# A change to a kernel

A Trainium2 kernel in raw Bass. Each change is traced through the code before it is run; then its result is given, and at the end why.

## The inputs

From the reference program:

~~~python
D_MODEL = 1024
BATCH = 1
SEQ = 1024
DEPTH = 1
HEAD_DIM = 64
POOL_WINDOWS = (2, 4, 8, 16)
POOL_GROUP_DIM = D_MODEL // 16
POOL_DIM = len(POOL_WINDOWS) * POOL_GROUP_DIM
ATTN_GROUPS = ((128, 1), (512, 4), (2048, 16))
N_ATTN_HEADS = (D_MODEL - POOL_DIM) // HEAD_DIM
HEADS_PER_GROUP = N_ATTN_HEADS // len(ATTN_GROUPS)
ATTN_DIM = N_ATTN_HEADS * HEAD_DIM
D_MIX = POOL_DIM + ATTN_DIM
D_IN = POOL_DIM + 3 * ATTN_DIM
D_FF = 64 * int(math.ceil(8 * D_MODEL / (3 * 64)))
RMS_EPS = 1e-6
kernel_name = "hymba_pool_dilated_alibi_macaron"
_drawn_inputs = setup_inputs
def setup_inputs(seed: int = 0) -> dict:
    key = jax.random.key(seed)
    ks = jax.random.split(key, 20)
    f32 = jnp.float32
    def nrm(k, shape, fan_in):
        return jax.random.normal(k, shape, f32) * (fan_in ** -0.5)
    def gain(k, n):
        return 1.0 + 0.02 * jax.random.normal(k, (DEPTH, n), f32)
    return {
        "x": jax.random.normal(ks[0], (BATCH, SEQ, D_MODEL), f32),
        "g_ffn1_pre": gain(ks[1], D_MODEL),
        "w1_gate": nrm(ks[2], (DEPTH, D_MODEL, D_FF), D_MODEL),
        "w1_up": nrm(ks[3], (DEPTH, D_MODEL, D_FF), D_MODEL),
        "w1_down": nrm(ks[4], (DEPTH, D_FF, D_MODEL), D_FF),
        "g_ffn1_post": gain(ks[5], D_MODEL),
        "g_mix_pre": gain(ks[6], D_MODEL),
        "w_in": nrm(ks[7], (DEPTH, D_MODEL, D_IN), D_MODEL),
        "w_pool_lin": nrm(ks[8], (DEPTH, len(POOL_WINDOWS), POOL_GROUP_DIM, POOL_GROUP_DIM), POOL_GROUP_DIM),
        "pool_scale": gain(ks[9], POOL_DIM),
        "w_out": nrm(ks[10], (DEPTH, D_MIX, D_MODEL), D_MIX),
        "g_mix_post": gain(ks[11], D_MODEL),
        "g_ffn2_pre": gain(ks[12], D_MODEL),
        "w2_gate": nrm(ks[13], (DEPTH, D_MODEL, D_FF), D_MODEL),
        "w2_up": nrm(ks[14], (DEPTH, D_MODEL, D_FF), D_MODEL),
        "w2_down": nrm(ks[15], (DEPTH, D_FF, D_MODEL), D_FF),
        "g_ffn2_post": gain(ks[16], D_MODEL),
    }
def setup_inputs(seed=0):
    import zlib
    import numpy as np
    out = dict(_drawn_inputs(seed))
    spreads = {}
    factors = {'g_ffn1_pre': 3.802,
     'g_ffn1_post': 5.631,
     'g_mix_pre': 3.698,
     'pool_scale': 12.003,
     'g_mix_post': 11.96,
     'g_ffn2_pre': 20.5,
     'g_ffn2_post': 36.563}
    for name, (base, spread) in spreads.items():
        noise = np.random.default_rng([zlib.crc32(name.encode()), seed]).standard_normal(out[name].shape)
        drawn = base * np.exp(spread * noise) if base else spread * noise
        out[name] = __import__('jax').numpy.asarray(drawn.astype(out[name].dtype))
    for name, factor in factors.items():
        out[name] = (out[name] * factor).astype(out[name].dtype)
    return out
~~~

## The kernel

This version passes the check below. Parts that the changes do not touch are left out, as marked.

~~~python
from contextlib import ExitStack
import numpy as np
import concourse.bass as bass
from concourse import mybir
F32 = mybir.dt.float32
F32R = mybir.dt.float32r
ALU = mybir.AluOpType
ACT = mybir.ActivationFunctionType
AX = mybir.AxisListType
P = 128
SEQ, D = 1024, 1024
HALF = SEQ // 2
HT = HALF // P
DT = D // P
# ... lines 15 to 18 left out
HEAD = 64
NGROUP, HPG = 3, 4
POOL_DIM = D // 4
POOL_WINDOWS = (2, 4, 8, 16)
DILATION = (1, 4, 16)
N_HEADS = NGROUP * HPG
SIDE = 64
RMS_EPS = 1e-6
QK_SCALE = HEAD ** -0.5
MASKED = 1e30
NT = SEQ // P
NTILES = NGROUP * NT
PAD = max(POOL_WINDOWS) // 2
# ... lines 32 to 34 left out
RAW_SLOTS, SPLIT_SLOTS = 4, 2
# ... lines 36 to 38 left out
IN_UNITS = (POOL_DIM + 3 * N_HEADS * HEAD) // P
OUT_UNITS = DT
# ... lines 41 to 45 left out
IN_U0 = [_starts[4], _starts[5]]
OUT_U0 = _starts[6]
# ... lines 48 to 53 left out
LO_CREDIT, USED_CREDIT, H_CREDIT, Z_CREDIT = RAW_SLOTS, SPLIT_SLOTS, 2, 2
ACC_ORDER = (2, 3, 0, 1)
_groups = [2 + 6 * a + 2 * g + e for g in range(NGROUP) for a in range(3) for e in range(2)]
IN_COLS = [_groups + [0, 1], [0, 1] + _groups]
STEPS = NTILES + 3
SCHEDULE = {
# ... lines 60 to 67 left out
    (13, "mid"): [("step", 9)], (13, "end"): [("step", 10)],
    (14, "mid"): [("v", 8)], (14, "end"): [("v", 9)],
    (15, "mid"): [("v", 10)], (15, "end"): [("v", 11), ("step", 11)],
    (16, "mid"): [("step", 12)], (16, "end"): [("step", 13)],
    (17, "mid"): [("step", 14)], (17, "end"): [("step", 15)],
# ... lines 73 to 86 stand in the diff
    u = u0 + k
    if isinstance(t, int):
        t, u = 0, u + BLOCK * t
    tails = sum(1 for v in TAIL_UNITS if v <= u and v % RAW_SLOTS == u % RAW_SLOTS)
# ... lines 91 to 107 left out
def layer_program(nc, io, out, xs1, xs2):
    ctx = ExitStack()
    with ctx:
        def sb(name, shape, dt=F32):
            return ctx.enter_context(nc.sbuf_tensor(name, shape, dt))
        def sem(name):
            return ctx.enter_context(nc.semaphore(name))
        raw = sb("raw", [P, RAW_SLOTS, D])
        w_hi = sb("w_hi", [P, SPLIT_SLOTS, D], F32R)
        w_lo = sb("w_lo", [P, SPLIT_SLOTS, D], F32R)
        with ExitStack() as first:
            y = first.enter_context(nc.sbuf_tensor("y", [P, HT, D], F32))
        with ExitStack() as second:
            u_pad = second.enter_context(nc.sbuf_tensor("u_pad", [P, 2, PAD + SEQ], F32))
            probsT = second.enter_context(nc.sbuf_tensor("probsT", [P, 2, 2, HPG * P], F32))
        sb("region_y", [P, 2 * (PAD + SEQ) + 2 * SEQ])
        with ExitStack() as first:
            x_tile = first.enter_context(nc.sbuf_tensor("x_tile", [P, D], F32))
            xn = first.enter_context(nc.sbuf_tensor("xn", [P, D], F32))
        with ExitStack() as second:
            probs = second.enter_context(nc.sbuf_tensor("probs", [P, 2, HPG, 2 * P], F32))
        sb("region_x", [P, 2 * D])
        with ExitStack() as first:
            g_post = first.enter_context(nc.sbuf_tensor("g_post", [P, D], F32))
            g_pre = first.enter_context(nc.sbuf_tensor("g_pre", [P, D], F32))
        with ExitStack() as second:
            wins = [second.enter_context(nc.sbuf_tensor(f"win{n}", [P, PAD + SEQ], F32)) for n in (0, 1)]
# ... lines 135 to 138 left out
        pool_scale = sb("pool_scale", [P, 2])
        neg_half = sb("neg_half", [P, 1])
        ss1, ms1, r1, ss2, ms2, r2 = (sb(n, [P, HT]) for n in ("ss1", "ms1", "r1", "ss2", "ms2", "r2"))
# ... lines 142 to 144 left out
        nat = sb("nat", [P, 2, NGROUP, NT * HPG])
        m_all = sb("m_all", [P, NT * HPG])
        den_sum = sb("den_sum", [P, NT * HPG])
        with ExitStack() as first:
            x_hi, x_lo = [None, None], [None, None]
            for n in (0, 1):
                x_hi[n] = first.enter_context(nc.sbuf_tensor(f"x_hi{n}", [P, DT, HALF], F32R))
                x_lo[n] = first.enter_context(nc.sbuf_tensor(f"x_lo{n}", [P, DT, HALF], F32R))
        with ExitStack() as second:
# ... lines 154 to 159 stand in the diff
            hs_hi = first.enter_context(nc.sbuf_tensor("hs_hi", [P, SPLIT_SLOTS, HALF], F32R))
            hs_lo = first.enter_context(nc.sbuf_tensor("hs_lo", [P, SPLIT_SLOTS, HALF], F32R))
            sil = first.enter_context(nc.sbuf_tensor("sil", [P, 2, HALF], F32))
            y_b = first.enter_context(nc.sbuf_tensor("y_b", [P, HT, D], F32))
        with ExitStack() as second:
            qk = second.enter_context(nc.sbuf_tensor("qk", [P, 12, SEQ], F32))
            vT = second.enter_context(nc.sbuf_tensor("vT", [P, 6, SEQ], F32))
        with ExitStack() as third:
            mixT = third.enter_context(nc.sbuf_tensor("mixT", [P, DT, SEQ], F32))
# ... lines 169 to 172 left out
        ps = ctx.enter_context(nc.psum_tensor("ps", [P, 8, 512], F32))
        junk = ps[:, 6:8, :].rearrange("p a b -> p (a b)")
        w_loaded = [sem(f"w_loaded{n}") for n in range(RAW_SLOTS)]
        hi_done = sem("hi_done")
        lo_done = sem("lo_done")
        used = sem("used")
# ... lines 179 to 197 left out
        x_in = sem("x_in")
        xnew_done = sem("xnew_done")
        x_out = sem("x_out")
        sq2_done = sem("sq2_done")
# ... lines 202 to 208 left out
        tr_done = sem("tr_done")
        tr_act = sem("tr_act")
# ... lines 211 to 213 left out
        smax_done = sem("smax_done")
        exp_done = sem("exp_done")
        pT_done = sem("pT_done")
        pT_act = sem("pT_act")
        pT_dve = sem("pT_dve")
        pv_done = sem("pv_done")
        o_done = sem("o_done")
        stat_step = sem("stat_step")
# ... lines 222 to 231 stand in the diff
                eng.wait_ge(s, n)
        x_in_dram = io["x"]
        JOBS = [
# ... lines 235 to 246 stand in the diff
        def copy_v(copy, b):
            bank = ps[:, TR_BANK[b], :]
            if 4 <= b < 8:
                c = b - 4
                n = 2 if c < 3 else 1
                copy(b, v_mid[:, 2 * c:2 * c + n, :].rearrange("p a b -> p (a b)"), bank[:, 0:n * HPG * HEAD])
            else:
# ... lines 254 to 260 stand in the diff
            copy(b, *own_half(rows_[:, g - 1, 0, :], ps[0:HPG, TR_BANK[b], :], g, c))
        def copy_o(copy, b):
            g, w, c = (b - TR_O) // 4, (b - TR_O) // 2 % 2, (b - TR_O) % 2
            copy(b, natural(mixT[:, 2 + 2 * g + w, :], g, c), as_permuted(ps[:, TR_BANK[b], :], g))
# ... lines 265 to 270 stand in the diff
            o = o_all[:, g * NT:(g + 1) * NT, :].rearrange("p n (h e) -> p (n h) e", e=HEAD)
            c = coef[:, g * NT * HPG:(g + 1) * NT * HPG].rearrange("p (a o) -> p a o", o=1)
            return eng.tensor_tensor(o, o, c.to_broadcast([P, NT * HPG, HEAD]), ALU.mult)
        block = ctx.enter_context(nc.Block())
        @block.sync
        def _(sp):
            def load(u0, t, k, dst_cols, src):
                sp.wait_ge(lo_done, t * BLOCK + (u0 + k - RAW_SLOTS + 1 + LO_CREDIT))
                slot = (u0 + k) % RAW_SLOTS
                for cols, s in zip(dst_cols, src):
                    sp.dma_start(cols(raw[:, slot, :]), s).then_inc(w_loaded[slot], 16)
# ... lines 282 to 285 left out
            def gate_up(p, u0):
# ... lines 287 to 289 left out
                first = 1 if u0 == 0 else 0
# ... lines 291 to 328 left out
            for p in (2, 3):
                gate_up(2, GU_U0[p])
                rows(io["w2_down"], DOWN_U0[p], DOWN_UNITS, TAIL)
            for i in range(HT):
                sp.wait_ge(*((last_pool, 1) if i == 1 else (last_dve, (1, 0, 2, 3)[i])))
                sp.dma_start(out[HALF + i * P:HALF + (i + 1) * P, :], y[:, i, :]).then_inc(last_out, 16)
            sp.wait_ge(last_out, 16 * HT)
# ... lines 336 to 342 stand in the diff
                w = act.activation(w_hi[:, s, :], raw[:, (u0 + k) % RAW_SLOTS, :], ACT.Copy)
# ... lines 344 to 350 stand in the diff
                    act.wait_ge(y_act, job["need"])
                    act.wait_ge(y_dve, job["need"])
                else:
                    act.wait_ge(y_act, job["y0"] + i + 1)
                    act.wait_ge(y_dve, job["y0"] + i + 1)
                if "Q0" not in job:
                    act.wait_ge(z_done, i + job["P0"])
                act.activation(junk, job["y"][:, bass.ds(i, 1), :].rearrange("p a b -> p (a b)"), ACT.Square,
                               accum_out=ss1[:, 0:1]).then_inc(sq1_done, 1)
            def sq2(i, job, junk=junk, c=0):
                if c == 0:
# ... lines 362 to 372 stand in the diff
                    a = act.activation(x_hi[job["half"]][at], src, ACT.Copy)
                a.then_inc(xhi_done, 1)
            def silu(u0, t, k, f0, j_par, rows_in=slice(0, P), rows_out=slice(0, P)):
                act.wait_ge(used, t * BLOCK + (u0 + k + 1 + USED_CREDIT))
                act.wait_ge(h_done, t * 2 + (f0 + k // 2 - 1 + H_CREDIT))
                act.activation(sil[rows_out, j_par, :], ps[rows_in, 2 * j_par, :], ACT.Silu).then_inc(sil_done, 1)
            def gate_up(p, side=None):
# ... lines 380 to 395 left out
                T = FT // 2
# ... lines 397 to 420 left out
            def project_in(hf, side):
                u0 = IN_U0[hf]
                for l in range(IN_UNITS):
# ... lines 424 to 445 left out
                    else:
                        g, a, e = (col - 2) // 2 % 3, (col - 2) // 6, col % 2
                        if a == 0:
                            scale = QK_SCALE
                        dst = vT[:, 2 * g + e, :] if a == 2 else qk[:, 6 * a + 2 * g + e, :]
                        dst, src = own_half(dst, src, g, hf)
# ... lines 452 to 454 left out
            def tr_copy(b, dst, src):
                act.wait_ge(tr_done, b + 1)
                act.activation(dst, src, ACT.Copy).then_inc(tr_act, 1)
            def exps(n):
                act.wait_ge(smax_done, n + 1)
                nk = P if n >= 2 * NT else 2 * P
                for h in range(HPG):
                    a = act.activation(probs[:, n % 2, h, 0:nk], probs[:, n % 2, h, 0:nk], ACT.Exp,
                                       bias=m_neg[:, n * HPG + h:n * HPG + h + 1],
                                       accum_out=den[:, n * HPG + h:n * HPG + h + 1])
                a.then_inc(exp_done, 1)
            def items(todo):
                for what, n in todo:
                    if what == "step":
                        if 0 <= n - 2 < 2 * NT:
                            act.wait_ge(pT_done, n - 1)
# ... lines 471 to 514 stand in the diff
                        if n == base + 1:
                            sq2(i, JOBS[4], junk_sb)
                        if n == base + 3:
                            x_hi_part(i, JOBS[4], 6)
            def last_tiles():
                for i in range(HT):
                    if i < HT - 1:
                        act.wait_ge(y_fin, FIN0_FFN[3] + i + 1)
                    else:
                        act.wait_ge(used, UNITS + USED_CREDIT)
                    if i >= 2:
                        act.wait_ge(sq1_done, JOBS[6]["P0"] + HT + i - 1)
                    act.activation((g_pre, xn)[i % 2][:, :], ps[:, 2 * i:2 * i + 2, :].rearrange("p a b -> p (a b)"),
                                   ACT.Square, accum_out=ss1[:, i:i + 1]).then_inc(sq1_done, 1)
            for i in range(HT):
                bank = i % 2 * 2
# ... lines 531 to 550 left out
            act.wait_ge(xlo_done, JOBS[5]["Q0"])
            gate_up(2, JOBS[5])
            down(2, GU_U0[3])
            gate_up(3, JOBS[6])
            down(3, None)
            last_tiles()
        @block.vector
# ... lines 558 to 589 stand in the diff
                for at, src in x_parts(i, job, bank):
                    a = dve.tensor_tensor(x_lo[job["half"]][at], src, x_hi[job["half"]][at].bitcast(F32), ALU.subtract)
                a.then_inc(xlo_done, 1)
            def times_up(u0, t, k, f0, j_par, dst, rows=slice(0, P), bank=None):
                dve.wait_ge(used, t * BLOCK + (u0 + k + 1 + USED_CREDIT))
                dve.wait_ge(sil_done, t * 2 + (f0 + k // 2 + 1))
                dve.tensor_tensor(dst, ps[rows, 2 * j_par + 1 if bank is None else bank, :], sil[rows, j_par, :],
                                  ALU.mult).then_inc(h_done, 1)
            def gate_up(p, side):
                u0, f0 = GU_U0[p], NFT * p
                def blk(t, side):
                    for k in range(BLOCK):
                        split(u0, t, k + 2)
                        if k % 2 == 1:
                            dst = h_all[:, bass.ds(t * 2 + k // 2, 1), :].rearrange("p a b -> p (a b)")
# ... lines 605 to 616 left out
                T = FT // 2
# ... lines 618 to 667 left out
            def maxima(n):
# ... lines 669 to 679 left out
                dve.tensor_reduce(m_neg[:, n * HPG:(n + 1) * HPG], probs[:, n % 2, :, 0:nk], AX.X, ALU.max,
                                  negate=True).then_inc(smax_done, 1)
            def items(todo):
                for what, n in todo:
                    if what == "step":
                        if 0 <= n - 2 < NTILES:
                            dve.wait_ge(pT_done, n - 1)
                            c = 1 if n - 2 < 2 * NT else 0
                            dve.tensor_copy(probsT[:, n % 2, c, :], ps[:, 4 + c, :]).then_inc(pT_dve, 1)
                        if 0 <= n - 3 < NTILES:
                            dve.wait_ge(pv_done, n - 2)
# ... lines 691 to 702 stand in the diff
                    ins.then_inc(stat_step, 1)
                def all_steps():
                    dve.wait_ge(stat_step, steps[0])
                step(dve.tensor_copy(nat[:, 0, 0, :], m_neg[:, 0:NT * HPG]))
                dve.wait_ge(exp_done, NT)
                step(dve.tensor_copy(nat[:, 1, 0, :], den[:, 0:NT * HPG]))
                dve.wait_ge(tr_done, TR_NAT + 1)
                back = ps[:, TR_BANK[TR_NAT], 0:4 * NT * HPG].rearrange("p (g s n) -> p g s n", g=2, s=2)
                for t in (0, 1):
                    a = dve.tensor_copy(nat[:, t, 1:3, :], back[:, :, t, :])
                    step(a) if t == 0 else a.then_inc(tr_dve, 1)
# ... lines 714 to 716 left out
                all_steps()
                step(dve.tensor_tensor(m_all[:, :], m_all[:, :], nat[:, 0, 2, :], ALU.min))
                all_steps()
                def each(ap):
# ... lines 721 to 726 stand in the diff
                step(dve.tensor_tensor(den_sum[:, :], nat[:, 1, 0, :], nat[:, 1, 1, :], ALU.add))
                all_steps()
                step(dve.tensor_tensor(den_sum[:, :], den_sum[:, :], nat[:, 1, 2, :], ALU.add))
                all_steps()
                step(dve.reciprocal(m_all[:, :], den_sum[:, :]))
                all_steps()
                dve.tensor_tensor(nat[:, 0, :, :], nat[:, 0, :, :], each(m_all[:, :]), ALU.mult).then_inc(coef_done, 1)
                dve.wait_ge(coef_done, 1)
                dve.tensor_copy(coef[:, 0:NT * HPG], nat[:, 0, 0, :]).then_inc(coef_done, 1)
                for b in range(TR_ROWS, TR_COEF):
# ... lines 737 to 767 stand in the diff
            def last_tiles():
                dve.wait_ge(x_last_in, 16)
                for i in range(HT):
                    dve.wait_ge(z_done, JOBS[6]["P0"] + HT + i + 1)
# ... lines 772 to 774 left out
                    if i != 1:
                        dve.wait_ge(last_scaled, i + 1)
                        dve.tensor_tensor(y[:, i, :], y[:, i, :], y_b[:, i, :], ALU.add).then_inc(last_dve, 1)
            dve.wait_ge(g_in, 16)
            first = JOBS[0]
# ... lines 780 to 804 left out
        def _(pool):
# ... lines 806 to 808 left out
            def rstd(ss, ms, r, ms_done, n, half, c=0):
                f = 4.0 if half else 1.0
                c = slice(c, c + 1)
                pool.tensor_scalar(ms[:, c], ss[:, c], f / D, f * RMS_EPS, ALU.mult, ALU.add).then_inc(ms_done, 1)
                pool.wait_ge(ms_done, n + 1)
                return pool.tensor_tensor(r[:, c], ms[:, c], neg_half[:, :], ALU.pow)
            def tile(i, job):
# ... lines 816 to 834 stand in the diff
                    pool.dma_start(g_post[:, :], io[post].to_broadcast([P, D])).then_inc(g_in, 16)
                if pre:
                    pool.dma_start(g_pre[:, :], io[pre].to_broadcast([P, D])).then_inc(g_in, 16)
            def job(n):
                pool.wait_ge(g_in, G_COUNT[n])
                for i in range(HT):
                    tile(i, JOBS[n])
            def pooling():
                n = [0]
                def step(ins):
# ... lines 845 to 850 left out
                for tt in range(2):
                    src, dst = u_pad[:, tt, :], wins[0][:, :]
                    for lvl in range(2 * tt + 2):
# ... lines 854 to 857 left out
                        if lvl >= 2 * tt:
                            rows = slice(lvl % 2 * HEAD, (lvl % 2 + 1) * HEAD)
# ... lines 860 to 865 left out
                        src, dst = dst, wins[(lvl + 1) % 2][:, :]
                assert n[0] == POOL_STEPS
            def pool_weights():
# ... lines 869 to 871 left out
                for n in range(len(POOL_WINDOWS)):
                    a = (n % 2) * HEAD
                    pool.dma_start(sel_w[a:a + HEAD, n // 2, a:a + HEAD], io["w_pool_lin"][n]).then_inc(w_pool_in, 16)
            gains(None, "g_ffn1_pre")
            for i in range(HT):
                pool.wait_ge(sq2_done, i + 1)
                rstd(ss2, ms2, r2, ms2_done, i, False, i).then_inc(r2_done, 1)
            pool.wait_ge(xn_done, HT)
            for n in (1, 2, 3):
                if n == 2:
                    gains("g_ffn1_post", "g_mix_pre")
                job(n)
            pool_weights()
# ... lines 885 to 899 stand in the diff
            for i in range(HT):
                n = JOBS[6]["P0"] + HT + i
                pool.wait_ge(sq1_done, n + 1)
                rstd(ss1, ms1, r1, ms1_done, n, True, i).then_inc(z_done, 1)
                if i == 2:
                    pool.wait_ge(x_last_in, 16)
                    pool.wait_ge(last_scaled, 2)
                    pool.tensor_tensor(y[:, 1, :], y[:, 1, :], y_b[:, 1, :], ALU.add).then_inc(last_pool, 1)
        @block.tensor
        def _(pe):
            pe.sem_inc(used, USED_CREDIT)
# ... lines 911 to 913 left out
            def weights_by_x(u0, t, k, half, bank, mid=()):
                s = split_ready(u0, t, k)
                hi = w_hi[:, s, :].rearrange("p (a f) -> p a f", a=DT)
                lo = w_lo[:, s, :].rearrange("p (a f) -> p a f", a=DT)
                for a in range(DT):
# ... lines 919 to 922 left out
                    mm = pe.matmul(ps[:, bank, :], lo[:, a, :], x_hi[half][:, a, :], start=False, stop=(a == DT - 1))
                mm.then_inc(used, 1)
            def transposes(i, job, bank=4, src=xn, earlier=1):
                n = i + job["Q0"]
                pe.wait_ge(xn_done, n + 1)
                wait(pe, xlo_done, n + 1 - earlier)
                for a in range(DT):
                    mm = pe.transpose(ps[:, bank + a // 4, a % 4 * P:(a % 4 + 1) * P], src[:, a * P:(a + 1) * P],
                                      ident[:, :])
                mm.then_inc(xT_done, 1)
# ... lines 933 to 935 left out
            def gate_up(p, half, side, d):
# ... lines 937 to 947 left out
                pe.wait_ge(xlo_done, side["Q0"] if "Q0" in side else 24)
                with pe.Fori(0, HT) as t:
                    for k in range(BLOCK):
                        unit(t, k, side)
                with pe.Fori(HT, FT // 2) as t:
                    for k in range(BLOCK):
# ... lines 954 to 971 stand in the diff
            def down(p):
                u0 = DOWN_U0[p]
                def left(i):
                    if i == 0:
# ... lines 976 to 981 left out
                T = DOWN_UNITS // BLOCK
# ... lines 983 to 1006 left out
            def tr_bank(b):
                before = [a for a in range(b) if TR_BANK[a] == TR_BANK[b]]
                if before:
                    tr_copied(pe, before[-1])
                return TR_BANK[b]
# ... lines 1012 to 1058 left out
            def turn(n):
# ... lines 1060 to 1069 left out
                for c in range(len(vs)):
                    for h in range(HPG):
                        mm = pe.transpose(ps[:, 4 + c, h * P:(h + 1) * P], probs[:, n % 2, h, c * P:(c + 1) * P],
                                          ident[:, :])
                mm.then_inc(pT_done, 1)
            def values(n):
                vs = window(n)[1]
                pe.wait_ge(pT_dve, n + 1)
                pe.wait_ge(pT_act, min(n + 1, 2 * NT))
                tr_copied(pe, (7, 11, 15)[n // NT])
                tr_copied(pe, (6, 10, 14)[n // NT])
                if n >= 1:
                    pe.wait_ge(o_done, n)
                for h in range(HPG):
                    for c, v in enumerate(vs):
                        o = h * HEAD
                        mm = pe.matmul(ps[:, 6, o:o + HEAD], probsT[:, n % 2, c, h * P:(h + 1) * P],
# ... lines 1087 to 1096 stand in the diff
                    mm = pe.transpose(ps[0:HPG, bank, T * P:(T + 1) * P], (m_neg, den)[s][:, n:n + HPG], ident[:, :])
                mm.then_inc(tr_done, 1)
            def items(todo):
                for what, n in todo:
                    if what == "v":
# ... lines 1102 to 1129 stand in the diff
                            n = ((g * 2 + s) * NT + j) * HPG
# ... lines 1131 to 1140 stand in the diff
                    mm.then_inc(tr_done, 1)
                for b in range(TR_ROWS, TR_COEF):
                    tr_copied(pe, b)
                bank = tr_bank(TR_COEF)
                for g in range(2):
                    for T in range(NT):
                        n = (g * NT + T) * HPG
# ... lines 1148 to 1179 stand in the diff
            gate_up(0, 0, JOBS[1], None)
            down(0)
            gate_up(1, 1, JOBS[2], Y0_FFN[0])
# ... lines 1183 to 1189 stand in the diff
            gate_up(3, 1, JOBS[6], Y0_FFN[2])
            down(3)
def constants():
    q, k2, k1 = np.arange(P)[:, None], np.arange(2 * P)[None, :], np.arange(P)[None, :]
    parts = []
# ... lines 1195 to 1199 left out
    for lvl, w in enumerate(POOL_WINDOWS):
        rows, tt = slice(lvl % 2 * HEAD, (lvl % 2 + 1) * HEAD), lvl // 2
# ... lines 1202 to 1222 left out
    xs1 = nc.dram_tensor("xs1_dram", (SEQ, D), F32).ap()
    xs2 = nc.dram_tensor("xs2_dram", (SEQ, D), F32).ap()
# ... lines 1225 to 1227 left out
~~~

## The check

Each version is built for the chip and then run in the instruction-level simulator with its race detector on. The run must end, and the outputs must be finite and agree with the reference within bounds. A version can fail by a data race, a semaphore race, a deadlock, NaN or inf, wrong values, a read of memory that it has not written, or a refusal by the build. The simulator fills memory that was never written with NaN and refuses most reads of bytes that still belong to an earlier tile.

## Change 1, to the kernel above

~~~diff
--- before.py
+++ after.py
@@ -73,14 +73,16 @@
     (18, "end"): [("step", 16)],
     (19, "mid"): [("step", 17)], (19, "end"): [("step", 18)],
 }
-AFTER_IN = [("v", 12), ("v", 13), ("v", 14), ("v", 15), ("step", 19), ("step", 20), ("stat", 16), ("step", 21),
-            ("stat", 17), ("step", 22), ("stat", 18), ("step", 23), ("stat", 19)]\
-    + [("step", m) for m in range(24, STEPS)]
-TR_STAT1, TR_STAT2, TR_NAT, TR_ROWS, TR_COEF, TR_O, TR_END = 16, 20, 24, 25, 29, 30, 42
-TR_BANK = [4 + b % 4 for b in range(8)] + [7] * 4 + [7, 0, 1, 7] + [7] * 4 + [0, 1, 2, 3] + [0] + [1, 2, 3, 0] + [1]\
-    + [(2, 3, 0, 1)[b % 4] for b in range(12)]
-TR_ON_ACT = [b % 2 == 0 for b in range(TR_NAT)] + [False] + [True, False, True, False] + [False]\
-    + [b % 2 == 0 for b in range(12)]
+AFTER_IN = [("v", 12), ("v", 13), ("v", 14), ("v", 15), ("step", 19), ("stat", 16), ("step", 20), ("stat", 17),
+            ("stat", 18), ("step", 21), ("stat", 19), ("pool", 20), ("step", 22), ("pool", 21), ("step", 23),
+            ("pool", 22), ("step", 24), ("pool", 23), ("stat", 24), ("stat", 25), ("stat", 26), ("stat", 27),
+            ("step", 25), ("nat", 28), ("out", 0), ("step", 26)]
+OUT_AFTER = [[2, 3], [4], [5]]
+TR_STAT1, TR_POOL, TR_STAT2, TR_NAT, TR_ROWS, TR_COEF, TR_O, TR_END = 16, 20, 24, 28, 29, 33, 34, 46
+TR_BANK = [4 + b % 4 for b in range(8)] + [7] * 4 + [7, 0, 1, 7] + [7] * 8 + [0, 1, 2, 3] + [7] + [6, 7, 6, 7] + [6]\
+    + [7, 6] * 6
+TR_ON_ACT = [b % 2 == 0 for b in range(TR_POOL)] + [True] * 4 + [b % 2 == 0 for b in range(TR_STAT2, TR_NAT)]\
+    + [False] + [True, False, True, False] + [False] + [b % 2 == 0 for b in range(TR_O, TR_END)]
 def s_banks(n):
     return 0 if n >= 19 and n % 2 else 2
 def loaded_count(u0, t, k):
@@ -154,6 +156,9 @@
             v_nat = second.enter_context(nc.sbuf_tensor("v_nat", [P, NGROUP, NT, HPG * HEAD], F32))
             v_mid = second.enter_context(nc.sbuf_tensor("v_mid", [P, NT - 1, HPG * HEAD], F32))
             sel_w = second.enter_context(nc.sbuf_tensor("sel_w", [P, 2, P], F32))
+            x_rows = second.enter_context(nc.sbuf_tensor("x_rows", [P, HT, D], F32))
+            xn_out = second.enter_context(nc.sbuf_tensor("xn_out", [P, D], F32))
+            hs_out = [second.enter_context(nc.sbuf_tensor(n, [P, SPLIT_SLOTS, 3 * P], F32R)) for n in ("mhi", "mlo")]
         sb("region1", [P, 2 * 2 * DT * HALF])
         with ExitStack() as first:
             h_all = first.enter_context(nc.sbuf_tensor("h_all", [P, NFT, HALF], F32))
@@ -222,10 +227,7 @@
         stat_exp = sem("stat_exp")
         coef_done = sem("coef_done")
         scaled = sem("scaled")
-        scaled_dve = sem("scaled_dve")
         pool_step = sem("pool_step")
-        pool_lin = sem("pool_lin")
-        mix_pool = sem("mix_pool")
         zeroed = sem("zeroed")
         def wait(eng, s, n):
             if not isinstance(n, int) or n > 0:
@@ -235,12 +237,12 @@
             dict(half=0, y=y, Q0=0), dict(half=1, y=y, Q0=4),
             dict(half=0, y=y, src=x_in_dram, dst=xs1, y0=0, need=4, P0=0, Q0=8),
             dict(half=1, y=y, src=x_in_dram, dst=xs1, y0=4, need=8, P0=4, Q0=12),
-            dict(half=0, y=y, src=xs1, dst=xs2, y0=8, P0=8, Q0=16),
+            dict(half=0, y=y, src=xs1, dst=xs2, y0=8, P0=8, Q0=16, rows=x_rows, xn=xn_out),
             dict(half=1, y=y_b, src=xs1, dst=xs2, y0=12, need=16, P0=12, Q0=20),
             dict(half=0, y=y, src=xs2, dst=out, y0=16, need=20, P0=16),
         ]
         G_COUNT = [16, 16, 48, 48, 80, 80, 96]
-        OUT_SIDE = {8: 0, 11: 1, 14: 2, 17: 3}
+        OUT_SIDE = {7: 0, 10: 1, 13: 2, 16: 3}
         def tr_copied(eng, b):
             on_act = TR_ON_ACT[b]
             eng.wait_ge(tr_act if on_act else tr_dve, sum(1 for a in TR_ON_ACT[:b + 1] if a == on_act))
@@ -254,7 +256,7 @@
                 g, c = (0, b) if b < 4 else ((b - 4) // 4, b % 4)
                 copy(b, v_nat[:, g, 2 * c:2 * c + 2, :].rearrange("p a b -> p (a b)"), bank)
         def copy_stat(copy, b):
-            g, s, c = 1 + (b - TR_STAT1) // 4, b // 2 % 2, b % 2
+            g, s, c = 1 if b < TR_POOL else 2, b // 2 % 2, b % 2
             copy(b, natural(rows_[:, g - 1, s, :], g, c), as_permuted(ps[0:HPG, TR_BANK[b], :], g))
         def copy_coef_rows(copy, b):
             g, c = 1 + (b - TR_ROWS) // 2, (b - TR_ROWS) % 2
@@ -265,6 +267,12 @@
         def x_parts(i, job, bank):
             return [((slice(None), slice(4 * b, 4 * b + 4), bass.ds(i * P, P)),
                      ps[:, bank + b, :].rearrange("p (a c) -> p a c", a=4)) for b in (0, 1)]
+        def x_at(i, job):
+            if "rows" in job:
+                return job["rows"][:, i, :]
+            if "src" in job:
+                return x_tile[:, :]
+            return y[:, bass.ds(i, 1), :].rearrange("p a b -> p (a b)")
         def mix_y(i):
             return (y, y_b)[i // HT][:, i % HT, :]
         def scale_out(eng, g):
@@ -336,7 +344,7 @@
         @block.scalar
         def _(act):
             act.sem_inc(z_evac, Z_CREDIT)
-            def split(u0, t, k, src=None, ready=None):
+            def split(u0, t, k, src=None, ready=None, dst=hs_hi):
                 s = (u0 + k) % SPLIT_SLOTS
                 act.wait_ge(w_loaded[(u0 + k) % RAW_SLOTS], loaded_count(u0, t, k))
                 act.wait_ge(used, t * BLOCK + (u0 + k - SPLIT_SLOTS + 1 + USED_CREDIT))
@@ -344,7 +352,7 @@
                 if src is not None:
                     if ready is not None:
                         act.wait_ge(*ready)
-                    w = act.activation(hs_hi[:, s, 0:src.shape[-1]], src, ACT.Copy)
+                    w = act.activation(dst[:, s, 0:src.shape[-1]], src, ACT.Copy)
                 w.then_inc(hi_done, 1)
             def sq1(i, job, junk=junk):
                 if "need" in job:
@@ -362,11 +370,9 @@
                     wait(act, ms2_done, i + job["Q0"])
                 if "src" in job:
                     act.wait_ge(xnew_done, i + job["P0"] + 1)
-                    src = x_tile[:, :]
                 else:
                     act.wait_ge(y_in[i] if job["half"] == 0 else y_half1_in, 16)
-                    src = y[:, bass.ds(i, 1), :].rearrange("p a b -> p (a b)")
-                act.activation(junk, src, ACT.Square, accum_out=ss2[:, c:c + 1]).then_inc(sq2_done, 1)
+                act.activation(junk, x_at(i, job), ACT.Square, accum_out=ss2[:, c:c + 1]).then_inc(sq2_done, 1)
             def x_hi_part(i, job, bank=4):
                 act.wait_ge(xT_done, i + job["Q0"] + 1)
                 for at, src in x_parts(i, job, bank):
@@ -471,44 +477,47 @@
                             act.activation(probsT[:, n % 2, 0, :], ps[:, 4, :], ACT.Copy).then_inc(pT_act, 1)
                         if n < NTILES:
                             exps(n)
-                    elif TR_ON_ACT[n]:
+                    elif what == "out":
+                        out_split(n)
+                    elif what == "pool":
+                        tt, c = (n - TR_POOL) // 2, n % 2
+                        act.wait_ge(tr_done, n + 1)
+                        act.activation(mixT[:, tt, c * HALF:(c + 1) * HALF], ps[:, TR_BANK[n], :], ACT.Copy,
+                                       scale=pool_scale[:, tt:tt + 1]).then_inc(tr_act, 1)
+                    elif what != "nat" and TR_ON_ACT[n]:
                         (copy_v if what == "v" else copy_stat)(tr_copy, n)
             def joint_softmax():
-                for b in range(TR_STAT2, TR_NAT):
-                    if TR_ON_ACT[b]:
-                        copy_stat(tr_copy, b)
-                act.wait_ge(pool_lin, 1)
-                for tt in range(2):
-                    for n in range(2):
-                        a = act.activation(mixT[:, tt, n * HALF:(n + 1) * HALF], ps[:, 4 + 2 * tt + n, :], ACT.Copy,
-                                           scale=pool_scale[:, tt:tt + 1])
-                a.then_inc(mix_pool, 1)
+                out_split(1)
                 act.wait_ge(stat_step, STAT_EXP)
                 e = nat[:, 0, :, :].rearrange("p g n -> p (g n)")
                 act.activation(e, e, ACT.Exp).then_inc(stat_exp, 1)
                 for b in range(TR_ROWS, TR_COEF):
                     if TR_ON_ACT[b]:
                         copy_coef_rows(tr_copy, b)
-                for b in range(TR_O, TR_END):
-                    if TR_ON_ACT[b]:
-                        copy_o(tr_copy, b)
+                for g in range(NGROUP):
+                    for b in range(TR_O + 4 * g, TR_O + 4 * g + 4):
+                        if TR_ON_ACT[b]:
+                            copy_o(tr_copy, b)
+                    for n in OUT_AFTER[g]:
+                        out_split(n)
             def out_split(n):
                 if n < 3 * OUT_UNITS:
                     tiles = OUT_TILES[n // OUT_UNITS]
-                    split(OUT_U0, 0, n, mixT[:, n % OUT_UNITS, tiles[0] * P:(tiles[-1] + 1) * P])
+                    if n < OUT_UNITS:
+                        b = TR_POOL + 2 * n if n < 2 else TR_O + 2 * (n - 2)
+                        tr_copied(act, b)
+                        tr_copied(act, b + 1)
+                    split(OUT_U0, 0, n, mixT[:, n % OUT_UNITS, tiles[0] * P:(tiles[-1] + 1) * P], dst=hs_out[0])
                 else:
                     split(OUT_U0, 0, n)
             def project_out():
-                tr_copied(act, TR_END - 2)
-                tr_copied(act, TR_END - 1)
-                out_split(0)
-                out_split(1)
                 for n in range(3 * OUT_UNITS):
                     p = n // OUT_UNITS
                     if n % OUT_UNITS == OUT_UNITS - 1:
                         evac_y(8 + 3 * p, FIN0_OUT[p], [mix_y(i)[:, 0:512] for i in OUT_TILES[p]], OUT_TILES[p],
                                OUT_U0 + n)
-                    out_split(n + 2)
+                    if n + 2 > OUT_AFTER[-1][-1]:
+                        out_split(n + 2)
                     for base, i in OUT_SIDE.items():
                         if n == base:
                             sq1(i, JOBS[4], junk_sb)
@@ -558,32 +567,30 @@
         def _(dve):
             dve.sem_inc(lo_done, LO_CREDIT)
             dve.sem_inc(h_done, H_CREDIT)
-            def split(u0, t, k, src=None):
+            def split(u0, t, k, src=None, parts=(hs_hi, hs_lo)):
                 s = (u0 + k) % SPLIT_SLOTS
                 dve.wait_ge(hi_done, t * BLOCK + (u0 + k + 1))
                 w = dve.tensor_tensor(w_lo[:, s, :], raw[:, (u0 + k) % RAW_SLOTS, :], w_hi[:, s, :].bitcast(F32),
                                       ALU.subtract)
                 if src is not None:
                     n = src.shape[-1]
-                    w = dve.tensor_tensor(hs_lo[:, s, 0:n], src, hs_hi[:, s, 0:n].bitcast(F32), ALU.subtract)
+                    w = dve.tensor_tensor(parts[1][:, s, 0:n], src, parts[0][:, s, 0:n].bitcast(F32), ALU.subtract)
                 w.then_inc(lo_done, 1)
             def x_new(i, job):
                 n = i + job["P0"]
                 dve.wait_ge(z_done, n + 1)
-                dve.wait_ge(x_in, n * 16 + 16)
-                dve.scalar_tensor_tensor(out=x_tile[:, :], in0=job["y"][:, bass.ds(i, 1), :].rearrange("p a b -> p (a b)"),
-                                         scalar=r1[:, 0:1], in1=x_tile[:, :], op0=ALU.mult, op1=ALU.add)\
+                dve.wait_ge(x_in, 16 * (job["P0"] + HT) if "rows" in job else n * 16 + 16)
+                x = x_at(i, job)
+                dve.scalar_tensor_tensor(out=x, in0=job["y"][:, bass.ds(i, 1), :].rearrange("p a b -> p (a b)"),
+                                         scalar=r1[:, 0:1], in1=x, op0=ALU.mult, op1=ALU.add)\
                    .then_inc(xnew_done, 1)
-            def x_norm(i, job, dst=xn, c=0):
+            def x_norm(i, job, dst=None, c=0):
                 n = i + job["Q0"]
                 dve.wait_ge(r2_done, n + 1)
-                if dst is xn:
+                if dst is None:
+                    dst = job.get("xn", xn)[:, :]
                     dve.wait_ge(xT_done, n)
-                if "src" in job:
-                    src = x_tile[:, :]
-                else:
-                    src = y[:, bass.ds(i, 1), :].rearrange("p a b -> p (a b)")
-                dve.scalar_tensor_tensor(out=dst[:, :], in0=src, scalar=r2[:, c:c + 1], in1=g_pre[:, :],
+                dve.scalar_tensor_tensor(out=dst, in0=x_at(i, job), scalar=r2[:, c:c + 1], in1=g_pre[:, :],
                                          op0=ALU.mult, op1=ALU.mult).then_inc(xn_done, 1)
             def x_lo_part(i, job, bank=4):
                 dve.wait_ge(xhi_done, i + job["Q0"] + 1)
@@ -691,12 +698,11 @@
                             dve.tensor_copy(o_all[:, n - 3, :], ps[:, 6, 0:HPG * HEAD]).then_inc(o_done, 1)
                         if n < NTILES:
                             maxima(n)
-                    elif not TR_ON_ACT[n]:
+                    elif what == "out":
+                        out_split(n)
+                    elif what != "nat" and not TR_ON_ACT[n]:
                         (copy_v if what == "v" else copy_stat)(tr_copy, n)
             def joint_softmax():
-                for b in range(TR_STAT2, TR_NAT):
-                    if not TR_ON_ACT[b]:
-                        copy_stat(tr_copy, b)
                 steps = [0]
                 def step(ins):
                     steps[0] += 1
@@ -721,6 +727,7 @@
                     return ap.rearrange("p (o n) -> p o n", o=1).to_broadcast([P, NGROUP, NT * HPG])
                 step(dve.tensor_tensor(nat[:, 0, :, :], each(m_all[:, :]), nat[:, 0, :, :], ALU.subtract))
                 assert steps[0] == STAT_EXP
+                out_split(1)
                 dve.wait_ge(stat_exp, 1)
                 step(dve.tensor_tensor(nat[:, 1, :, :], nat[:, 1, :, :], nat[:, 0, :, :], ALU.mult))
                 all_steps()
@@ -737,31 +744,30 @@
                     if not TR_ON_ACT[b]:
                         copy_coef_rows(tr_copy, b)
                 tr_copy(TR_COEF, coef[:, NT * HPG:], ps[:, TR_BANK[TR_COEF], 0:2 * NT * HPG])
-                tr_copied(dve, TR_COEF)
-                scale_out(dve, 1).then_inc(scaled_dve, 1)
-                scale_out(dve, 2).then_inc(scaled_dve, 1)
-                for b in range(TR_O, TR_END):
-                    if not TR_ON_ACT[b]:
-                        copy_o(tr_copy, b)
+                for g in range(NGROUP):
+                    for b in range(TR_O + 4 * g, TR_O + 4 * g + 4):
+                        if not TR_ON_ACT[b]:
+                            copy_o(tr_copy, b)
+                    for n in OUT_AFTER[g]:
+                        out_split(n)
             def out_split(n):
                 if n < 3 * OUT_UNITS:
                     tiles = OUT_TILES[n // OUT_UNITS]
-                    split(OUT_U0, 0, n, mixT[:, n % OUT_UNITS, tiles[0] * P:(tiles[-1] + 1) * P])
+                    split(OUT_U0, 0, n, mixT[:, n % OUT_UNITS, tiles[0] * P:(tiles[-1] + 1) * P], hs_out)
                 else:
                     split(OUT_U0, 0, n)
             def project_out():
-                out_split(0)
-                out_split(1)
                 dve.wait_ge(g_in, G_COUNT[4])
                 for n in range(3 * OUT_UNITS):
                     p = n // OUT_UNITS
                     if n % OUT_UNITS == OUT_UNITS - 1:
                         evac_y(FIN0_OUT[p], [mix_y(i)[:, 512:1024] for i in OUT_TILES[p]], OUT_U0 + n)
-                    out_split(n + 2)
+                    if n + 2 > OUT_AFTER[-1][-1]:
+                        out_split(n + 2)
                     for base, i in OUT_SIDE.items():
-                        if n == base:
+                        if n == base + 1:
                             x_new(i, JOBS[4])
-                        if n == base + 1:
+                        if n == base + 2:
                             x_norm(i, JOBS[4])
                         if n == base + 3:
                             x_lo_part(i, JOBS[4], 6)
@@ -816,19 +822,20 @@
                 if "src" in job:
                     n = i + job["P0"]
                     row = bass.ds(i * P + job["half"] * HALF, P)
-                    pool.dma_start(x_tile[:, :], job["src"][row, :]).then_inc(x_in, 16)
+                    if "rows" not in job:
+                        pool.dma_start(x_tile[:, :], job["src"][row, :]).then_inc(x_in, 16)
                     pool.wait_ge(sq1_done, n + 1)
                     rstd(ss1, ms1, r1, ms1_done, n, job["y0"] in Y0_FFN)
                     yt = job["y"][:, i, :]
                     pool.tensor_tensor(yt, yt, g_post[:, :], ALU.mult).then_inc(z_done, 1)
                     pool.wait_ge(xnew_done, n + 1)
-                    pool.dma_start(job["dst"][row, :], x_tile[:, :]).then_inc(x_out, 16)
+                    pool.dma_start(job["dst"][row, :], x_at(i, job)).then_inc(x_out, 16)
                 if "Q0" in job:
                     q = i + job["Q0"]
                     pool.wait_ge(sq2_done, q + 1)
                     rstd(ss2, ms2, r2, ms2_done, q, False).then_inc(r2_done, 1)
                     pool.wait_ge(xn_done, q + 1)
-                if "src" in job:
+                if "src" in job and "rows" not in job:
                     pool.wait_ge(x_out, n * 16 + 16)
             def gains(post, pre):
                 if post:
@@ -885,15 +892,21 @@
             pool.wait_ge(const_in, 3 * 16)
             pooling()
             gains("g_mix_post", "g_ffn2_pre")
+            pool.wait_ge(used, IN_U0[1] + IN_UNITS + USED_CREDIT)
+            for i in range(HT):
+                pool.dma_start(x_rows[:, i, :], xs1[i * P:(i + 1) * P, :]).then_inc(x_in, 16)
             pool.wait_ge(coef_done, 2)
             scale_out(pool, 0).then_inc(scaled, 1)
             tr_copied(pool, TR_COEF)
+            scale_out(pool, 1).then_inc(scaled, 1)
+            scale_out(pool, 2).then_inc(scaled, 1)
             pool.memset(h_all[:, FT, :], 0.0).then_inc(zeroed, 1)
             pool.wait_ge(zeroed, 4)
             pool.memset(neg_half[:, :], -0.5).then_inc(zeroed, 1)
             pool.wait_ge(zeroed, 5)
-            for n in (4, 5):
-                job(n)
+            job(4)
+            pool.wait_ge(x_out, 16 * 3 * HT)
+            job(5)
             gains("g_ffn2_post", None)
             pool.dma_start(y_b[:, :, :], xs2[HALF:SEQ, :].rearrange("(i p) d -> p i d", p=P)).then_inc(x_last_in, 16)
             job(6)
@@ -954,18 +967,18 @@
                         unit(t, k)
                 for k in range(3):
                     unit(FT // 2, k)
-            def accumulate(u0, t, k, first, last, tiles=ACC_ORDER, rows=slice(0, P), after=None):
+            def accumulate(u0, t, k, first, last, tiles=ACC_ORDER, after=None, h=(hs_hi, hs_lo)):
                 s = split_ready(u0, t, k)
                 tiles = sorted(tiles) if last else tiles
                 for i in tiles:
                     if after is not None:
                         after(i)
-                    hi, lo = hs_hi[rows, s, i * P:(i + 1) * P], hs_lo[rows, s, i * P:(i + 1) * P]
+                    hi, lo = (part[:, s, i * P:(i + 1) * P] for part in h)
                     for n in (0, 1):
                         acc, cols = ps[:, 2 * i + n, :], slice(n * 512, (n + 1) * 512)
-                        pe.matmul(acc, hi, w_hi[rows, s, cols], start=first, stop=False)
-                        pe.matmul(acc, hi, w_lo[rows, s, cols], start=False, stop=False)
-                        mm = pe.matmul(acc, lo, w_hi[rows, s, cols], start=False, stop=last)
+                        pe.matmul(acc, hi, w_hi[:, s, cols], start=first, stop=False)
+                        pe.matmul(acc, hi, w_lo[:, s, cols], start=False, stop=False)
+                        mm = pe.matmul(acc, lo, w_hi[:, s, cols], start=False, stop=last)
                     if last and i != tiles[-1]:
                         mm.then_inc(y_fin, 1)
                 mm.then_inc(used, 1)
@@ -1087,10 +1100,10 @@
                                        v[:, h * HEAD:(h + 1) * HEAD], start=(c == 0), stop=(c == len(vs) - 1))
                 mm.then_inc(pv_done, 1)
             def turn_stat(b):
-                g, s, c = 1 + (b - TR_STAT1) // 4, b // 2 % 2, b % 2
+                g, s, c = 1 if b < TR_POOL else 2, b // 2 % 2, b % 2
                 pe.wait_ge(exp_done, (g + 1) * NT)
                 if b >= TR_STAT2:
-                    pe.wait_ge(o_done, NTILES)
+                    pe.wait_ge(smax_done, NTILES)
                 bank = tr_bank(b)
                 for T in range(4):
                     n = (g * NT + 4 * c + T) * HPG
@@ -1102,28 +1115,28 @@
                         turn_v(n)
                     elif what == "stat":
                         turn_stat(n)
-                    else:
+                    elif what == "pool":
+                        pool_linear(n)
+                    elif what == "nat":
+                        turn_back(n)
+                    elif what == "step":
                         if 0 <= n - 2 < NTILES:
                             turn(n - 2)
                         if 0 <= n - 3 < NTILES:
                             values(n - 3)
                         if n < NTILES:
                             scores(n)
-            def joint_softmax():
-                for b in range(TR_STAT2, TR_NAT):
-                    turn_stat(b)
+            def pool_linear(b):
                 pe.wait_ge(pool_step, POOL_STEPS)
                 pe.wait_ge(w_pool_in, 16 * len(POOL_WINDOWS))
-                tr_copied(pe, 18)
-                tr_copied(pe, 19)
-                for tt in range(2):
-                    for n in range(2):
-                        mm = pe.matmul(ps[:, 4 + 2 * tt + n, :], sel_w[:, tt, :],
-                                       u_pad[:, tt, PAD + n * HALF:PAD + (n + 1) * HALF], start=True, stop=True)
-                mm.then_inc(pool_lin, 1)
-                for b in range(TR_STAT2, TR_NAT):
-                    tr_copied(pe, b)
-                bank = tr_bank(TR_NAT)
+                tt, c = (b - TR_POOL) // 2, b % 2
+                bank = tr_bank(b)
+                pe.matmul(ps[:, bank, :], sel_w[:, tt, :], u_pad[:, tt, PAD + c * HALF:PAD + (c + 1) * HALF],
+                          start=True, stop=True).then_inc(tr_done, 1)
+            def turn_back(b):
+                for a in range(TR_STAT2, TR_NAT):
+                    tr_copied(pe, a)
+                bank = tr_bank(b)
                 for g in range(2):
                     for s in range(2):
                         for j in range(NT):
@@ -1131,10 +1144,13 @@
                             mm = pe.transpose(ps[:, bank, n:n + HPG], rows_[:, g, s, j * P:(j + 1) * P],
                                               ident[0:HPG, 0:HPG])
                 mm.then_inc(tr_done, 1)
+            def turn_coefficients():
                 pe.wait_ge(coef_done, 1)
                 for b in range(TR_ROWS, TR_COEF):
                     g, c = 1 + (b - TR_ROWS) // 2, (b - TR_ROWS) % 2
                     bank = tr_bank(b)
+                    if b == TR_ROWS:
+                        pe.wait_ge(o_done, NTILES)
                     for j in range(4):
                         n = (4 * c + j) * HPG
                         mm = pe.transpose(ps[0:HPG, bank, j * P:(j + 1) * P], nat[:, 0, g, n:n + HPG], ident[:, :])
@@ -1148,32 +1164,33 @@
                         mm = pe.transpose(ps[:, bank, n:n + HPG], rows_[:, g, 0, T * P:(T + 1) * P],
                                           ident[0:HPG, 0:HPG])
                 mm.then_inc(tr_done, 1)
-                for b in range(TR_O, TR_END):
-                    g, w, c = (b - TR_O) // 4, (b - TR_O) // 2 % 2, (b - TR_O) % 2
-                    if (b - TR_O) % 4 == 0:
-                        if g == 0:
-                            pe.wait_ge(scaled, 1)
-                        else:
-                            pe.wait_ge(scaled_dve, g)
+            def turn_outputs(g):
+                pe.wait_ge(scaled, g + 1)
+                for b in range(TR_O + 4 * g, TR_O + 4 * g + 4):
+                    w, c = (b - TR_O) // 2 % 2, (b - TR_O) % 2
                     bank = tr_bank(b)
                     for T in range(4):
                         mm = pe.transpose(ps[:, bank, T * P:(T + 1) * P],
                                           o_all[:, g * NT + 4 * c + T, w * P:(w + 1) * P], ident[:, :])
                     mm.then_inc(tr_done, 1)
             def project_out():
-                for b in range(TR_END - 4, TR_END):
-                    tr_copied(pe, b)
+                pe.wait_ge(pT_act, 2 * NT)
+                pe.wait_ge(pT_dve, NTILES)
                 for n in range(3 * OUT_UNITS):
+                    if n == 1:
+                        turn_coefficients()
+                    if 1 <= n <= NGROUP:
+                        turn_outputs(n - 1)
+                    for base, i in OUT_SIDE.items():
+                        if n == base + 4:
+                            transposes(i, JOBS[4], 6, xn_out)
                     p, l = n // OUT_UNITS, n % OUT_UNITS
-                    for base, i in OUT_SIDE.items():
-                        if n == base + 3:
-                            transposes(i, JOBS[4], 6)
                     def left(i):
                         if p > 0:
                             y_banks_free(8 + 3 * (p - 1), 2 * i)
                             y_banks_free(8 + 3 * (p - 1), 2 * i + 1)
                     accumulate(OUT_U0, 0, n, l == 0, l == OUT_UNITS - 1, range(len(OUT_TILES[p])),
-                               after=left if l == 0 else None)
+                               after=left if l == 0 else None, h=hs_out)
             pe.wait_ge(ident_in, 16)
             for i in range(HT):
                 transposes(i, JOBS[0], 4 + i % 2 * 2, y_b[:, i, :], earlier=2)
@@ -1183,7 +1200,6 @@
             down(1)
             project_in(JOBS[3], Y0_FFN[1])
             project_in_and_attend()
-            joint_softmax()
             project_out()
             gate_up(2, 0, JOBS[5], Y0_LAST_OUT)
             down(2)
~~~

### Trace

1. The diff, in order.
- Schedule: stat, pool, nat and "out" items move into `AFTER_IN`; `TR_*`, `TR_BANK` and `TR_ON_ACT` are renumbered to 46 entries.
- `x_rows`, `xn_out` and `hs_out` join the second view of region1.
- Semaphores `scaled_dve`, `pool_lin` and `mix_pool` are dropped; `JOBS[4]` gets rows/xn; `OUT_SIDE` bases become 7, 10, 13, 16.
- `copy_stat` indices change; `x_at` is new.
- ScalarE: `split` gets `dst`; pool copies and `out_split` interleave.
- VectorE: the same split order; `x_new`/`x_norm` shift by one unit; group scaling leaves.
- Pool: prefetch of `x_rows`, three `scale_out` calls, an `x_out` wait before `job(5)`.
- PE: `accumulate` takes `h`; transposes move inside `project_out`.

2. Space. The second view holds `v_nat` 6144, `v_mid` 1792, `sel_w` 256, `x_rows` 4096, `xn_out` 1024 and `hs_out` 2×768 floats, which is 14848 against 16384 reserved. It fits. `x_rows` lies on `x_hi[1]` (8192–12288); `xn_out` and `hs_out` lie inside `x_lo[1]`.

3. Does PE still read `x_hi[1]` when the prefetch writes it? Pool waits `used` at `IN_U0[1] + IN_UNITS + USED_CREDIT`, the last input unit. For `hs_out`, `out_split(0)` waits `tr_copied(act, 20)`. That copy waits `tr_done`, from a matmul issued after the last input unit. The Trainium skill (TensorE) states that matmuls start and complete in program order, so those reads are over.

4. Indices. Banks: 16–23 use 7; 24–27 use 0–3; 28 uses 7; 29–32 use 6,7,6,7; 33 uses 6; 34–45 alternate 7,6. `AFTER_IN` visits 12 through 28 in rising order, so the prefix counts in `tr_copied` match each engine's real order. `TR_ON_ACT` gives VectorE 28, 30, 32, 33; the nat copy increments `tr_dve` once. In `copy_stat`, 24//2%2 = 0 and 26//2%2 = 1, so m and den land in the proper rows.

5. Banks 0–3 for stats 24–27: can scores still be unread there? `turn_stat` waits `smax_done >= NTILES`, incremented by the reduce after the last score is drained. Scores end at step 23 and the stats come after step 24. Their exponentials are covered by `exp_done >= 24`.

6. `mixT` shares bytes with `qk`. Pool copies write `mixT` rows 0 and 1, the q rows of group 0 by `qk[:, 6 * a + 2 * g + e, :]`. Only tiles 0–7 need them, and PE passed those before matmul 20, whose `tr_done` the copy awaits. Rows 2–7 are written only after `turn_outputs`, past every score. The old `hs_hi` would overlap row 11 of `qk`, but `out_split` now uses `hs_out`.

7. Opening of `project_out`: unit 0 accumulates into banks 0–5, given pieces no wider than three tiles. Banks 0–3 are released because `turn_back` waited `tr_copied` for 24–27; banks 4–5 by `pT_act >= 16` and `pT_dve >= 24`. Bank 6 is first reused at `TR_ROWS`, under `pe.wait_ge(o_done, NTILES)`. Bank 7 chains through `tr_bank`. `OUT_TILES` itself is not printed; `hs_out`'s width and the `8 + 3 * p` bookkeeping agree with three tiles a pass.

8. Is there a wait cycle through the two split slots? `out_split(n)` needs unit n-2 finished.
- Units 0 and 1 are split before `coef_done`. PE does unit 0, then coefficients, then `turn_outputs(0)`.
- ScalarE copies 34 and 36, VectorE 35 and 37; then split 2 needs unit 0. PE does unit 1, and split 3 needs it.
- At n=2, `turn_outputs(1)` needs 38 copied before 40; ScalarE arrives there after split 3, whose unit 1 precedes. Split 4 needs unit 2, whose split is already done.
- At n=3, group 2 is copied after split 4; split 5 needs unit 3.
- In the loop `n + 2 > 5` starts at n=4 with split 6, so none is skipped or repeated. No cycle.

9. The coefficient chain: ScalarE's `out_split(1)` precedes the exponential and needs only the last input unit. VectorE's `out_split(1)` waits only `hi_done`. `turn_back` sits before step 26 and requires copies 24–27, listed earlier on both engines. PE at n=0 needs split 0, queued by both engines before step 26. Closed.

10. Who orders `mixT` for the splits? ScalarE waits for b and b+1: unit 2 for 34, 35; unit 7 for 44, 45. `hi_done` carries that to VectorE. For pool rows, `tr_copied` covers ScalarE's own writes. Each unit therefore sees both halves.

11. `scale_out` for groups 1 and 2 on Pool: `o_all` must hold the last output copy. `tr_copied(pool, TR_COEF)` depends on `turn_coefficients`, which waits `o_done >= NTILES`. Group 0's copies, tiles 0–7, were observed earlier by PE's `o_done` waits. Operands stay in SBUF, legal for GpSimd.

12. Side job 4, first trip: `sq1` at 7, `x_new` and `sq2` at 8, `x_norm` at 9, `x_hi_part` and `x_lo_part` at 10. PE transposes stand before unit 11, whose split was queued at 9. ScalarE at 10 waits only for those transposes. Last trip: 16, 17, 18, 19, with PE at 20; tile 3 is evacuated at 15, before `sq1` at 16. Banks 6 and 7 are clear: unit 7's split has already waited for 44 and 45. Writing `x_hi[0]` over `v_nat` follows all value matmuls.

13. DMA counts: job 4 waits `x_in` at 16·(8+4)=192, the full total, so no partial count is trusted. The DMA page of the Trainium skill says only the full increment means the data landed. `x_out` at 192 gates `job(5)`, after which `x_hi[1]` may overwrite `x_rows`, because `xT_done` needs job 5's `r2_done`. `JOBS[5]` continues at 208.

14. Dropped names: every printed use of the three semaphores is removed. `accumulate` lost `rows`; the calls in `down` are left out and cannot be judged. `pool_scale` readiness still follows `const_in`, `pool_step` and `tr_done`.

15. No fault follows from the printed lines. The riskiest new access is `hs_out` and `x_rows` over the live half-1 activations; the `used` wait and the `tr_copied` pair close it. The early accumulation into banks 0–5 is closed by the `tr_copied` and `pT` waits. The forecast is a pass, with residual doubt in the hidden lines.

Verdict before the run: it passes the check (chance of passing: 83 in 100).

### Result

The version passed the check.

## Why change 1 passed

A near version failed with a data race:

~~~text
RaceCondition: Single-core race (core 0)
READ(mixT) without proper synchronization with prior op WRITE(mixT) which is Activation instruction #499, but this READ is only synchronized with Activation instructions through #498.
Prior Instruction I-1646 : ACT Activation wait:S[tr_done]>=37 out=[dt.float32@mixT_set+3072:[[8192, 128], [1, 512]]] in=[dt.float32@ps_set+3584:[[4096, 128], [1, 512]], 0, 1, 0] func=ActivationFunctionType.Copy  update:S[tr_act]++1
Current Instruction I-1655 : ACT Activation out=[dt.float32r@mhi_set+384:[[768, 128], [1, 384]]] in=[dt.float32@mixT_set+3072:[[8192, 128], [1, 384]], 0, 1, 0] func=ActivationFunctionType.Copy  update:S[hi_done]++1
~~~

From that version to this one:

~~~diff
--- before.py
+++ after.py
@@ -504,6 +504,8 @@
                 if n < 3 * OUT_UNITS:
                     tiles = OUT_TILES[n // OUT_UNITS]
-                    if 2 <= n < OUT_UNITS and n % 2 == 0:
-                        tr_copied(act, TR_O + 4 * (n // 2 - 1) + 3)
+                    if n < OUT_UNITS:
+                        b = TR_POOL + 2 * n if n < 2 else TR_O + 2 * (n - 2)
+                        tr_copied(act, b)
+                        tr_copied(act, b + 1)
                     split(OUT_U0, 0, n, mixT[:, n % OUT_UNITS, tiles[0] * P:(tiles[-1] + 1) * P], dst=hs_out[0])
                 else:
~~~

The easiest place to break is ScalarE reading `mixT` rows that ScalarE itself has just written, now that splits sit between the group copies. `OUT_AFTER[0]` places units 2 and 3 right after copies 34 to 37; ScalarE makes 34 and 36, VectorE makes 35 and 37.

The near version's message names the pair. Instruction I-1646, waiting `tr_done` at 37, is copy 36 and writes `mixT_set+3072`, which is row 3. I-1655 then reads row 3 into slot 1 of `mhi`, which is `out_split(3)`. The near version waited only for even units, with `tr_copied(act, TR_O + 4 * (n // 2 - 1) + 3)`. For n = 2 that is copy 37, a VectorE copy, so nothing covered ScalarE's own copy 36.

Copy 34 was likely covered through the bank 7 chain: PE waits for it in `tr_bank(36)`, and ScalarE waits for `tr_done` from 36.

The passing version waits per unit, `tr_copied(act, b)` and `tr_copied(act, b + 1)`. Unit 3 therefore waits for 36 and 37.

The rule comes from the message: program order on ScalarE does not synchronize a read with an earlier write. The VectorE page of the Trainium skill reports stale same-engine reads on trn2 for a ScalarE accumulator output. This pair on a chip is not run.

The trace in hindsight. The forecast was right. Step 10 decided it: `tr_copied` for b and b+1 covers both halves of each unit, and the near version's message is what follows without the wait for 36.

Step 9 is false where it says `out_split(1)` "needs only the last input unit". ScalarE's split also waits for `w_loaded`, and for `tr_copied` on 22 and 23, since b = 20 + 2. Both copies stand earlier in `AFTER_IN`, so the conclusion survives.

Step 12 is too narrow where it says "ScalarE at 10 waits only for those transposes". That is true of `x_hi_part`, but at n = 10 ScalarE also runs `out_split(12)`, which waits for unit 10 and `w_loaded`, and `sq1` for tile 1. Unit 10 comes before the transposes on PE and tile 1 is evacuated at 7, so no cycle follows.

Step 1's "shift by one unit" holds only relative to `base`: with bases lowered by one, `x_new` and `x_norm` stay at units 8 and 9 for tile 0, as step 12 has them.

Step 7 rested on the left-out `OUT_TILES`, step 6 on the unprinted `NFT`, step 5 on the left-out lines of `maxima`, and step 14 left the calls in `down` unjudged. The pass settles these for the simulator's check. Nothing here was run on a chip.

To carry over. When splits are interleaved with copies shared by two engines, check for each unit that the reading engine waits for every copy of that row, its own included, and work out which engine's counter each `tr_copied` index really waits on.
